# A change to a kernel

A Trainium2 kernel in raw Bass. Each change is traced through the code before it is run; then its result is given, and at the end why.

## The inputs

From the reference program:

~~~python
D_MODEL = 2048
BATCH = 1
SEQ = 256
DEPTH = 1
HEAD_DIM = 128
N_ATT_HEADS = 8
N_KV_GROUPS = 2
HEADS_PER_GROUP = N_ATT_HEADS // N_KV_GROUPS
ATT_WIDTH = N_ATT_HEADS * HEAD_DIM
KV_WIDTH = N_KV_GROUPS * HEAD_DIM
N_CONV_GROUPS = 8
CONV_WIDTH = N_CONV_GROUPS * HEAD_DIM
MIX_WIDTH = ATT_WIDTH + CONV_WIDTH
N_MIX_GROUPS = N_ATT_HEADS + N_CONV_GROUPS
N_BRANCH = 3
CMP_BLOCK = 32
CMP_STRIDE = 16
CMP_HIDDEN = 512
SLC_BLOCK = 64
N_SELECT = 16
WINDOW = 512
Q_BLOCK = 128
CONV_K = 3
PEER_HEADS = 8
N_KEYS = 128
N_EXPERTS = N_KEYS * N_KEYS
PEER_QDIM = 256
PEER_HALF = PEER_QDIM // 2
PEER_TOPK = 16
TOKEN_CHUNK = 128
ALPHA = (2.0 * DEPTH) ** 0.25
BETA = (8.0 * DEPTH) ** -0.25
LN_EPS = 1e-5
RMS_EPS = 1e-6
NEG_INF = -1e30
FORCE_BONUS = 1e4
SPLIT_SIZES = (ATT_WIDTH, KV_WIDTH, KV_WIDTH, KV_WIDTH, KV_WIDTH, KV_WIDTH, KV_WIDTH,
               N_ATT_HEADS * N_BRANCH, CONV_WIDTH, CONV_WIDTH, CONV_WIDTH)
IN_WIDTH = sum(SPLIT_SIZES)
def setup_inputs(seed: int = 0) -> dict:
    key = jax.random.key(seed)
    ks = jax.random.split(key, 24)
    L, D = DEPTH, D_MODEL
    nrm = lambda k, shape, sc: jax.random.normal(k, shape, jnp.float32) * sc
    col_scale = np.concatenate([
        np.ones(ATT_WIDTH), np.ones(KV_WIDTH), np.full(KV_WIDTH, BETA), np.ones(KV_WIDTH),
        np.full(KV_WIDTH, BETA), np.ones(KV_WIDTH), np.full(KV_WIDTH, BETA),
        np.ones(N_ATT_HEADS * N_BRANCH), np.full(CONV_WIDTH, BETA), np.ones(CONV_WIDTH),
        np.ones(CONV_WIDTH)]).astype(np.float32)
    return {
        'x': nrm(ks[0], (BATCH, SEQ, D), 1.0),
        'w_in': nrm(ks[1], (L, D, IN_WIDTH), D ** -0.5) * jnp.asarray(col_scale),
        'cmp_k_pos': nrm(ks[2], (L, CMP_BLOCK, HEAD_DIM), 0.1),
        'cmp_k_w1': nrm(ks[3], (L, CMP_BLOCK * HEAD_DIM, CMP_HIDDEN), (CMP_BLOCK * HEAD_DIM) ** -0.5),
        'cmp_k_b1': nrm(ks[4], (L, CMP_HIDDEN), 0.01),
        'cmp_k_w2': nrm(ks[5], (L, CMP_HIDDEN, HEAD_DIM), CMP_HIDDEN ** -0.5),
        'cmp_v_pos': nrm(ks[6], (L, CMP_BLOCK, HEAD_DIM), 0.1),
        'cmp_v_w1': nrm(ks[7], (L, CMP_BLOCK * HEAD_DIM, CMP_HIDDEN), (CMP_BLOCK * HEAD_DIM) ** -0.5),
        'cmp_v_b1': nrm(ks[8], (L, CMP_HIDDEN), 0.01),
        'cmp_v_w2': nrm(ks[9], (L, CMP_HIDDEN, HEAD_DIM), CMP_HIDDEN ** -0.5),
        'conv_w': nrm(ks[10], (L, CONV_K, CONV_WIDTH), 0.5),
        'head_norm_g': 1.0 + nrm(ks[11], (L, MIX_WIDTH), 0.02),
        'w_out': nrm(ks[12], (L, MIX_WIDTH, D), BETA * MIX_WIDTH ** -0.5),
        'ln1_g': 1.0 + nrm(ks[13], (L, D), 0.02),
        'ln1_b': nrm(ks[14], (L, D), 0.01),
        'w_query': nrm(ks[15], (L, D, PEER_HEADS * PEER_QDIM), D ** -0.5),
        'sub_keys': nrm(ks[16], (L, PEER_HEADS, 2, N_KEYS, PEER_HALF), PEER_HALF ** -0.5),
        'expert_u': nrm(ks[17], (L, N_EXPERTS, D), D ** -0.5),
        'expert_v': nrm(ks[18], (L, N_EXPERTS, D), BETA),
        'ln2_g': 1.0 + nrm(ks[19], (L, D), 0.02),
        'ln2_b': nrm(ks[20], (L, D), 0.01),
    }
def setup_inputs(seed=0):
    import zlib
    import numpy as np
    out = dict(_drawn_inputs(seed))
    spreads = {}
    factors = {'cmp_k_pos': 3.051, 'cmp_k_b1': 31.207, 'cmp_v_b1': 2.96, 'ln2_g': 8.508, 'ln2_b': 16.746}
    for name, (base, spread) in spreads.items():
        noise = np.random.default_rng([zlib.crc32(name.encode()), seed]).standard_normal(out[name].shape)
        drawn = base * np.exp(spread * noise) if base else spread * noise
        out[name] = __import__('jax').numpy.asarray(drawn.astype(out[name].dtype))
    for name, factor in factors.items():
        out[name] = (out[name] * factor).astype(out[name].dtype)
    return out
~~~

## The kernel

This version passes the check below. Parts that the changes do not touch are left out, as marked.

~~~python
import concourse.bass as bass
from concourse import mybir
F32 = mybir.dt.float32
F32R = mybir.dt.float32r
BF16 = mybir.dt.bfloat16
U32 = mybir.dt.uint32
ALU = mybir.AluOpType
ACT = mybir.ActivationFunctionType
AX = mybir.AxisListType
P = 128
D = 2048
SEQ = 256
KC = D // P
HD = 128
NH, NG = 8, 2
R = NH // NG
ATT_W = NH * HD
CONV_W = 1024
KV0 = ATT_W
GATE0 = KV0 + 6 * 256
U0 = GATE0 + 3 * NH
B0 = U0 + CONV_W
C0 = B0 + CONV_W
NCMP = (SEQ - 32) // 16 + 1
CHID = 512
NKEY = 128
TOPK = 16
NU = 16
RU = 8
RV = 7
AHEAD = 4
EARLY_V = 4
PH = 8
V0_PICKS = TOPK * PH
PE_PICKS = V0_PICKS + TOPK
RD = 8
SPLIT = TOPK * NU - 12
HALF = D // 2
FD = 40
FA = 24
ROWS = (NKEY - FD) * NKEY
SUM0_AT = 8
G_TOK = 8
NG_T = P // G_TOK
PICKS = (P, P - 2 * TOPK)
IDS_AT = {(0, 4): 1, (8, 9): 10, (9, 1): 11, (9, 9): 12, (10, 1): 13, (10, 9): 14, (11, 1): 15}
IDS_AT.update({(n, 1): n + 1 for n in range(1, 9)})
HOT0_AT = {178 + 5 * b // 2: b for b in range(NG_T)}
HOT1_AT = {14 * TOPK + 5 + 3 * b // 2: b for b in range(NG_T)}
HTW = SEQ + 2
TCOL = (slice(0, P), slice(P + 2, SEQ + 2))
JOBS = [(0, (0,)), (1, (0,)), (0, (1,)), (1, (1,))] + [(h, (0, 1)) for h in range(2, PH)]
QBANK = (4, 2)
SBANK = (7, 6)
ALPHA = 2.0 ** 0.25
SCALE = HD ** -0.5
LN_EPS = 1e-5
RMS_EPS = 1e-6
MASKED = 1e30
SLOPES = [2.0 ** (-8.0 * (h + 1) / NH) for h in range(NH)]
RING = 6
TILES = 22
KORD = [[0, 1, 2, 3, 8, 9, 10, 11, 4, 5, 6, 7, 12, 13, 14, 15]] + [list(range(KC))] * 3
def item_table():
    order = [("T", t, c) for t in range(2) for c in range(8)]
    for t in range(2, 10):
        for c in range(8):
            order += [("C", 8 * (t - 2) + c), ("T", t, c)]
    order += [("T", t, c) for t in range(10, TILES) for c in range(8)]
    order += [("O", j, i) for j in range(4) for i in range(KC)]
    return order
ORDER = item_table()
ITEM = {key: n for n, key in enumerate(ORDER)}
N_ITEMS = len(ORDER)
def T(t, c):
    return ITEM["T", t, c]
def C(q):
    return ITEM["C", q]
def O(j, i):
    return ITEM["O", j, i]
def done(t):
    return T(t, 7) + 1
def chunk_end(n):
    return T(n // 2, 4 * (n % 2) + 3) + 1 if n < 2 * TILES else O((n - 2 * TILES) // 4, 4 * (n % 4) + 3) + 1
def chunk_loads(n):
    return n // 4 + (n % 4 >= 2)
def kind_of(t):
    return ("c", "c", "K", "V", "Q", "Q", "C", "U", "B", "C", "U", "B", "K", "V", "Q", "Q", "C", "U", "B", "C", "U", "B")[t]
def evicted(t):
    act_tiles = [i for i in range(TILES) if kind_of(i) in "KVQC"]
    dve_tiles = [i for i in range(TILES) if kind_of(i) in "cUB"]
    return ("acc_act", act_tiles.index(t) + 1) if t in act_tiles else ("acc_dve", dve_tiles.index(t) + 1)
TAP_AT = {7: ((8, 2), (8, 3), (8, 4)), 10: ((12, 0), (12, 2), (12, 3)), 17: ((19, 0), (19, 2), (19, 3)),
          20: ((21, 5), (21, 6), (21, 7))}
def build(nc, x, w_in, cmp_k_pos, cmp_k_w1, cmp_k_b1, cmp_k_w2, cmp_v_pos, cmp_v_w1, cmp_v_b1, cmp_v_w2,
          conv_w, head_norm_g, w_out, ln1_g, ln1_b, w_query, sub_keys, expert_u, expert_v, ln2_g, ln2_b, out):
    x_v = x[0].rearrange("(t p) d -> p t d", p=P)
    out_v = out[0].rearrange("(t p) d -> p t d", p=P)
    win_v = w_in[0].rearrange("(k p) c -> p k c", p=P)
    kv_v = w_in[0][:, KV0 + 512:GATE0].rearrange("(k p) (b v g c) -> v g b p k c", p=P, b=2, v=2, g=NG)
    wout_v = w_out[0].rearrange("(k p) c -> p k c", p=P)
    wq_v = w_query[0].rearrange("(k p) c -> p k c", p=P)
    w1_v = [w[0].rearrange("(j p) c -> p j c", p=P) for w in (cmp_k_w1, cmp_v_w1)]
    base = (nc.sbuf_base + 511) // 512 * 512
    top = [base]
    def at(name, shape, dt, offset=None):
        n = 2 if dt is BF16 else 4
        for s in shape[1:]:
            n *= s
        if offset is None:
            offset, top[0] = top[0], top[0] + (n + 31) // 32 * 32
        assert offset + n <= nc.sbuf_usable_end, name
        return nc.alloc_sbuf_tensor_at(name, shape, dt, offset=offset)
    K = 1024
    o_act = top[0]
    act_hi = at("act_hi", [P, KC, SEQ], F32R)
    act_lo = at("act_lo", [P, KC, SEQ], F32R)
    top[0] += 512
    w_hi = at("w_hi", [P, RING, 512], F32R)
    kT1 = at("kT1", [P, 2, SEQ], F32)
    v_sb1 = at("v_sb1", [P, 2, 2, HD], F32)
    o_ring = top[0]
    w_ring = at("w_ring", [P, 4, 8, 256], F32, o_ring)
    oc = o_ring + 16 * K
    top[0] = oc + 128 * K
    xh = at("xh", [P, 2, D], F32, oc + 16 * K)
    mix_hi = at("mix_hi", [P, KC, SEQ], F32R, oc + 32 * K)
    mix_lo = at("mix_lo", [P, KC, SEQ], F32R, oc + 48 * K)
    pos = [oc + 64 * K]
    def tmp(name, shape, dt=F32):
        n = 4
        for s in shape[1:]:
            n *= s
        t = at(name, shape, dt, pos[0])
        pos[0] += (n + 31) // 32 * 32
        assert pos[0] <= oc + 112 * K, name
        return t
    kT = [tmp("kT0", [P, 2, SEQ]), kT1]
    v_sb = [tmp("v_sb0", [P, 2, 2, HD]), v_sb1]
    o_qT = pos[0]
    qT = tmp("qT", [P, R, SEQ])
    sc1 = tmp("sc1", [P, 2, 256])
    sc0 = tmp("sc0", [P, 2, 128])
    scc = tmp("scc", [P, 2, 16])
    pT1 = tmp("pT1", [P, 2, 2, 128])
    pT0 = tmp("pT0", [P, 2, 128])
    pTc = tmp("pTc", [16, 2, 128])
    mx = tmp("mx", [P, 6])
    nmx = tmp("nmx", [P, 6])
    sums = tmp("sums", [P, 6])
    rg = tmp("rg", [P, 6])
    cu = tmp("cu", [P, 2, SEQ + 2])
    dist1 = tmp("dist1", [P, 256])
    dist0 = tmp("dist0", [P, 128])
    distc = tmp("distc", [P, 2, 16])
    validc = tmp("validc", [P, 2, 16])
    nslope = tmp("nslope", [P, NH])
    gates = tmp("gates", [P, NH, 6])
    prow = tmp("prow", [104, P])
    lnrow = tmp("lnrow", [32, P])
    kc_all = tmp("kc_all", [P, 2, 16])
    vc_all = tmp("vc_all", [16, 2, HD])
    ones = tmp("ones", [P, P])
    onerow = tmp("onerow", [1, 32])
    b1row = tmp("b1row", [1, 2, CHID])
    gsig = tmp("gsig", [P, 2, 3 * NH])
# ... lines 167 to 191 left out
    def rtmp(name, shape, dt=F32):
        n = 4
        for s in shape[1:]:
            n *= s
        t = at(name, shape, dt, rpos[0])
        rpos[0] += (n + 31) // 32 * 32
        assert rpos[0] <= oc + 112 * K, name
        return t
# ... lines 200 to 256 left out
    psum_all = nc.alloc_psum_tensor("psum_all", [P, 8, 512], F32)
# ... lines 258 to 268 left out
    S = {n: nc.alloc_semaphore(n) for n in names}
    s_w = [nc.alloc_semaphore(f"s_w{i}") for i in range(4)]
    s_x = [nc.alloc_semaphore(f"s_x{i}") for i in range(4)]
    s_wh = [nc.alloc_semaphore(f"s_wh{i}") for i in range(4)]
    s_w1 = [nc.alloc_semaphore(f"s_w1_{i}") for i in range(5)]
    s_wa = [nc.alloc_semaphore(f"s_wa{i}") for i in range(4)]
    s_wb = [nc.alloc_semaphore(f"s_wb{i}") for i in range(4)]
    s_u = [nc.alloc_semaphore(f"s_u{i}") for i in range(RU)]
    s_v = [nc.alloc_semaphore(f"s_v{i}") for i in range(RV)]
    s_d = [nc.alloc_semaphore(f"s_d{i}") for i in range(RD)]
    def bview(i, *shape):
        n = 1
        for s in shape:
            n *= s
        names_ = "abc"[:len(shape)]
        if len(shape) == 1:
            return bank[i][:, 0:n]
        return bank[i][:, 0:n].rearrange("p (%s) -> p %s" % (" ".join(names_), " ".join(names_)),
                                         **dict(zip(names_, shape)))
    def raw_item(n):
        key = ORDER[n]
        if key[0] == "C":
            return w1_ring[:, key[1] // 2 % 5, key[1] % 2, :]
        if key[0] == "O":
            return wo_ring[:, key[2] // 4, key[2] % 4, :]
        t, c = key[1:]
        return w_ring[:, (2 * t + c // 4) % 4, 2 * (c % 4):2 * (c % 4) + 2, :].rearrange("p k c -> p (k c)")
    def same_bank_before(n):
        before = [m for m in range(n) if JOBS[m][0] % 2 == JOBS[n][0] % 2]
        return before[-1] + 1 if before else 0
    def gb_count(n):
        return sum(1 for h, ts in JOBS[:n + 1] if 0 in ts)
    def query_done(n):
        h, ts = JOBS[n]
        if h % 2 and 1 in ts:
            return "wq_used", 2 * h + 2
        return "q_mm", sum(1 for g, us in JOBS[:n + 1] if not (g % 2 and 1 in us))
# ... lines 306 to 309 left out
        def load_x(q):
            sp.dma_start(xh[:, :, 512 * q:512 * q + 512], x_v[:, :, 512 * q:512 * q + 512]).then_inc(s_x[q], 16)
# ... lines 312 to 333 left out
        def load_wq(j, q):
            for n in range(2):
                sp.dma_start(wq_ring[j % 2][:, q, 2 * n:2 * n + 2, :],
                             wq_v[:, 4 * q + 2 * n:4 * q + 2 * n + 2, 512 * j:512 * j + 512]
                             ).then_inc((s_wa, s_wb)[j % 2][q], 16)
# ... lines 339 to 347 left out
                    sp.wait_ge(S["y_conv"], 4)
                    sp.wait_ge(S["norm_mm"], 8)
                    load_wq(0, r)
        sp.wait_ge(S["slot_used"], N_ITEMS)
        sp.dma_start(ln_b[:, :], ln1_b.partition_broadcast(P).rearrange("p a d -> p (a d)")).then_inc(S["s_lnb"], 16)
        for q in range(3):
            load_wq(1, q)
        sp.wait_ge(S["h1_ok"], 1)
        load_wq(1, 3)
        for j in range(2, 4):
            for q in range(4):
                sp.wait_ge(S["wq_used"], 4 * (j - 2) + q + 1)
                load_wq(j, q)
        for f in range(FD):
            if f < RD:
                sp.wait_ge(S["dots_done"], TOPK * NU - RU + f + 1)
            else:
                sp.wait_ge(S["dense_used"], f - RD + 1)
            first = ROWS + NKEY * f
            sp.dma_start(u_slot[f % RD][:, :], expert_v[0][first:first + NKEY, :]).then_inc(s_d[f % RD], 16)
        sp.wait_ge(S["dots_done"], TOPK * NU)
        for row, src in ((ln2g_sb, ln2_g), (ln2b_sb, ln2_b)):
            sp.dma_start(row[:, :], src.partition_broadcast(P).rearrange("p a d -> p (a d)")
                         ).then_inc(S["s_ln2row"], 16)
        sp.wait_ge(S["final_ok"], 1)
        last = TOPK * NU - 1
        sp.wait_ge(s_v[last % RV], 16 * (last // RV + 1))
        sp.dma_start(out_v[:, 0, :], y0[:, :]).then_inc(S["s_out"], 16)
        for q in range(4):
            sp.wait_ge(S["final_ok"], q + 2)
            sp.dma_start(out_v[:, 1, 512 * q:512 * q + 512], xh[:, 1, 512 * q:512 * q + 512]).then_inc(S["s_out"], 16)
        sp.wait_ge(S["s_out"], 16 * 5)
    @block.gpsimd
    def _(pool):
        nc.gpsimd.memset(ident[:, :], 0.0)
        pool.drain()
        nc.gpsimd.affine_select(out=ident[:, :], in_=ident[:, :], compare_op=ALU.not_equal, fill=1.0,
                                base=0, pattern=[[-1, P]], channel_multiplier=1).then_inc(S["s_ident"], 1)
        small = [
            (prow[40:72, :], cmp_k_pos[0]),
            (prow[72:104, :], cmp_v_pos[0]),
            (prow[0:24, :], conv_w[0].rearrange("j (b c) -> (j b) c", c=P)),
            (prow[24:40, :], head_norm_g[0].rearrange("(b c) -> b c", c=P)),
            (lnrow[0:16, :], ln1_g[0].rearrange("(b c) -> b c", c=P)),
            (lnrow[16:32, :], ln1_b[0].rearrange("(b c) -> b c", c=P)),
            (b1row[0:1, 0, :], cmp_k_b1),
            (b1row[0:1, 1, :], cmp_v_b1),
        ]
        for dst, src in small:
            pool.dma_start(dst, src).then_inc(S["s_small"], 16)
        nc.gpsimd.memset(blk_hl[:, :, :, 30:32].bitcast(F32), 0.0)
        nc.gpsimd.memset(gw_hl[:, :, 24:32].bitcast(F32), 0.0)
        nc.gpsimd.memset(ones[:, :], 1.0 / HD)
        nc.gpsimd.memset(onerow[:, :], 1.0)
        nc.gpsimd.memset(eps[:, 0:1], RMS_EPS)
        nc.gpsimd.memset(eps[:, 1:2], LN_EPS)
        nc.gpsimd.memset(cu[:, :, :], 0.0)
        nc.gpsimd.memset(scc[:, :, :], 0.0)
        nc.gpsimd.memset(validc[:, :, :], 1.0)
        nc.gpsimd.memset(kc_all[:, :, :], 0.0)
        for h in range(NH):
            nc.gpsimd.memset(nslope[:, h:h + 1], -SLOPES[h])
        kw = dict(allow_small_or_imprecise_dtypes=True)
        nc.gpsimd.iota(iota_key[:, :], [[1, NKEY]], base=0, channel_multiplier=0, **kw)
        nc.gpsimd.iota(iota_row[:, :], [[1, FD]], base=NKEY - FD, channel_multiplier=0, **kw)
        nc.gpsimd.iota(dist1[:, :], [[-1, 256]], base=128, channel_multiplier=1, **kw)
        nc.gpsimd.iota(dist0[:, :], [[-1, 128]], base=0, channel_multiplier=1, **kw)
        nc.gpsimd.iota(distc[:, :, :], [[128, 2], [-16, 16]], base=0, channel_multiplier=1, **kw)
        pool.drain()
        nc.gpsimd.tensor_scalar(distc[:, :, :], distc[:, :, :], -15.5, None, ALU.add)
        nc.gpsimd.affine_select(out=dist1[:, :], in_=dist1[:, :], compare_op=ALU.is_ge, fill=MASKED,
                                base=128, pattern=[[-1, 256]], channel_multiplier=1)
        nc.gpsimd.affine_select(out=dist0[:, :], in_=dist0[:, :], compare_op=ALU.is_ge, fill=MASKED,
                                base=0, pattern=[[-1, 128]], channel_multiplier=1)
        pool.drain()
        nc.gpsimd.affine_select(out=distc[:, :, :], in_=distc[:, :, :], compare_op=ALU.is_ge, fill=MASKED,
                                base=-31, pattern=[[128, 2], [-16, 16]], channel_multiplier=1)
        nc.gpsimd.affine_select(out=validc[:, :, :], in_=validc[:, :, :], compare_op=ALU.is_ge, fill=0.0,
                                base=-31, pattern=[[128, 2], [-16, 16]], channel_multiplier=1)
        pool.drain()
        pool.nop().then_inc(S["s_const"], 1)
        def load_w1(i):
            if i >= 5:
                pool.wait_ge(S["lo_done"], C(2 * (i - 5) + 1) + 1)
            pool.dma_start(w1_ring[:, i % 5, :, :], w1_v[i // 16][:, 2 * (i % 16):2 * (i % 16) + 2, :]
                           ).then_inc(s_w1[i % 5], 16)
        pool.wait_ge(s_w[2], 32)
        for i in range(3):
            load_w1(i)
        pool.dma_start(gw[:, :, :], win_v[:, :, GATE0:GATE0 + 24]).then_inc(S["s_gw"], 16)
        for i in range(3, 8):
            load_w1(i)
        for kv in range(2):
            pool.dma_start(w2[:, kv, :, :], (cmp_k_w2, cmp_v_w2)[kv][0].rearrange("(m p) d -> p m d", p=P)
                           ).then_inc(S["s_cw2"], 16)
        for i in range(8, 32):
            load_w1(i)
        pool.wait_ge(S["lo_done"], C(63) + 1)
        pool.dma_start(ln_g[:, :], ln1_g.partition_broadcast(P).rearrange("p a d -> p (a d)")).then_inc(S["s_lnrow"], 16)
        pool.wait_ge(S["slot_used"], done(21))
        pool.dma_start(skeys[:, :, :], sub_keys[0].rearrange("h c n d -> n (h c) d")).then_inc(S["s_skeys"], 16)
        def gather_u(n, k):
            m = TOPK * n + k
            if k == 0:
                pool.wait_ge(S["ids_ok"], n + 2 if n else 1)
            if m == 8:
                pool.wait_ge(S["ids_ok"], 2)
            if 2 <= m <= 6:
                pool.wait_ge(S["t1_mm"], min(m - 1, 4))
            if m >= RU:
                pool.wait_ge(S["dots_done"], m - RU + 1)
            nc.gpsimd.indirect_dma_start(out=u_slot[m % RU][:, :], out_offset=None, in_=expert_u[0],
                                         in_offset=bass.IndirectOffsetOnAxis(ap=eid[:, n, k:k + 1], axis=0)
                                         ).then_inc(s_u[m % RU], 16)
        def gather_v(n, k):
            m = TOPK * n + k
            if m == 0:
                pool.wait_ge(S["wq_used"], 12)
            if m == EARLY_V:
                pool.wait_ge(S["wq_used"], 16)
            if RV <= m < PE_PICKS + RV:
                pool.wait_ge(S["v_used"], m - RV + 1)
            if m >= PE_PICKS + RV:
                pool.wait_ge(S["v_dve"], m - RV - PE_PICKS + 1)
                if m - RV >= SPLIT:
                    pool.wait_ge(S["v_left"], m - RV - SPLIT + 1)
            src = bass.IndirectOffsetOnAxis(ap=eid[:, n, k:k + 1], axis=0)
            if n < NU - 2:
                nc.gpsimd.indirect_dma_start(out=v_slot[m % RV][:, :], out_offset=None, in_=expert_v[0], in_offset=src,
                                             bounds_check=ROWS - 1, oob_is_err=False).then_inc(s_v[m % RV], 16)
            else:
                nc.gpsimd.indirect_dma_start(out=v_slot[m % RV][:, :], out_offset=None, in_=expert_v[0], in_offset=src
                                             ).then_inc(s_v[m % RV], 16)
        for m in range(TOPK * AHEAD):
            gather_u(m // TOPK, m % TOPK)
            if m == TOPK * AHEAD - 9:
                for k in range(EARLY_V):
                    gather_v(0, k)
        sent = TOPK * AHEAD
        for m in range(EARLY_V, TOPK * NU):
            while sent < min(TOPK * NU, TOPK * AHEAD + (m + 1) * 5 // 4):
                gather_u(sent // TOPK, sent % TOPK)
                sent += 1
            if m == PE_PICKS:
                while sent < TOPK * NU:
                    gather_u(sent // TOPK, sent % TOPK)
                    sent += 1
            gather_v(m // TOPK, m % TOPK)
    @block.tensor
    def _(pe):
        def t_slot(t, c):
            n = T(t, c)
            pe.wait_ge(S["lo_done"], n + 1)
            r = n % RING
            for kk in range(2):
                k = 2 * c + kk
                for b in range(2):
                    o = bank[t % 2][:, 256 * b:256 * b + 256]
                    half = slice(128 * b, 128 * b + 128)
                    if kind_of(t) != "V":
                        w = slice(256 * kk + 128 * b, 256 * kk + 128 * b + 128)
                        pairs = ((w_hi[:, r, w], act_hi[:, k, :]), (w_hi[:, r, w], act_lo[:, k, :]),
                                 (w_lo[:, r, w], act_hi[:, k, :]))
                    else:
                        w = slice(256 * kk, 256 * kk + 256)
                        pairs = ((act_hi[:, k, half], w_hi[:, r, w]), (act_hi[:, k, half], w_lo[:, r, w]),
                                 (act_lo[:, k, half], w_hi[:, r, w]))
                    for i, (st, mv) in enumerate(pairs):
                        ins = nc.tensor.matmul(o, st, mv, start=(k == 0 and b == 0 and i == 0),
                                               stop=(k == KC - 1 and i == 2), skip_group_check=True)
            ins.then_inc(S["slot_used"], 1)
        def transpose_unit(u):
            if u % 2 == 0:
                pe.wait_ge(s_x[u // 2], 16)
            if u >= 4:
                pe.wait_ge(S["tr_lo"], u - 3)
            for kk in range(2):
                for t in range(2):
                    col = 128 * (2 * u + kk)
                    ins = nc.tensor.transpose(bank[4 + u % 4][:, 256 * kk + 128 * t:256 * kk + 128 * t + 128],
                                              xh[:, t, col:col + 128], ident[:, :])
            ins.then_inc(S["tr_done"], 1)
        def c_slot(q):
            n = C(q)
            kv, j = divmod(q, 32)
            acc = bank[(2, 4)[kv]]
            if j == 0:
                pe.wait_ge(S["blk_ready"], kv + 1)
            pe.wait_ge(S["lo_done"], n + 1)
            nc.tensor.matmul(acc[0:62, :], blk_hl[:, kv, j, 0:62], w_hi[:, n % RING, :], start=(j == 0), stop=False,
                             skip_group_check=True)
            nc.tensor.matmul(acc[0:30, :], blk_hl[:, kv, j, 0:30], w_lo[:, n % RING, :], start=False, stop=False,
                             skip_group_check=True).then_inc(S["slot_used"], 1)
            if j == 31:
                nc.tensor.matmul(acc[0:30, :], onerow[0:1, 0:30], b1row[0:1, kv, :], start=False, stop=False,
                                 skip_group_check=True).then_inc(S["hid_mm"], 1)
        def hid_sum(kv):
            pe.wait_ge(S["hraw_ok"], kv + 1)
            nc.tensor.matmul(bank[(2, 4)[kv]][0:30, :], ident[0:62, 32:62], hraw[0:62, kv, :], start=False, stop=True,
                             skip_group_check=True).then_inc(S["hsum_mm"], 1)
        def hid_transposes():
            pe.wait_ge(S["hid_ready"], 2)
            for kv in range(2):
                for m in range(4):
                    o = bank[5][:, 128 * kv + 32 * m:128 * kv + 32 * m + 30]
                    ins = nc.tensor.transpose(o, hid[0:30, kv, 128 * m:128 * m + 128], ident[0:30, 0:30])
            ins.then_inc(S["hidT_mm"], 1)
        def compressed():
            pe.wait_ge(S["hidT_ok"], 1)
            pe.wait_ge(S["s_cw2"], 32)
            for m in range(4):
                nc.tensor.matmul(bank[6][:, 0:30], w2[:, 0, m, :], hidT[:, 0, m, 0:30], start=(m == 0), stop=(m == 3))
            for g in range(NG):
                for m in range(4):
                    ins = nc.tensor.matmul(bank[7][0:NCMP, 128 * g:128 * g + 128], hidT[:, 1, m, 15 * g:15 * g + 15],
                                           w2[:, 1, m, :], start=(m == 0), stop=(m == 3))
            ins.then_inc(S["cmp_mm"], 1)
        def gate_logits():
            pe.wait_ge(S["gw_ready"], 1)
            for k in range(KC):
                nc.tensor.matmul(bank[3][0:56, 0:SEQ], gw_hl[:, k, 0:56], act_hi[:, k, :], start=(k == 0), stop=False,
                                 skip_group_check=True)
                ins = nc.tensor.matmul(bank[3][0:24, 0:SEQ], gw_hl[:, k, 0:24], act_lo[:, k, :], start=False,
                                       stop=(k == KC - 1), skip_group_check=True)
            ins.then_inc(S["gate_mm"], 1)
        def gate_transposes():
            pe.wait_ge(S["graw_ok"], 1)
            for t in range(2):
                ins = nc.tensor.transpose(bank[7][:, 64 * t:64 * t + 56], g_raw[0:56, 128 * t:128 * t + 128], ident[0:56, 0:56])
            ins.then_inc(S["gateT_mm"], 1)
        def score(g, r):
            if r == 0 and g == 0:
                pe.wait_ge(S["cmp_ok"], 1)
                pe.wait_ge(S["s_const"], 1)
            if r == 0 and g:
                pe.wait_ge(S["rms_ok"], 4)
            if r % 2 == 0:
                pe.wait_ge(S["acc_act"], evicted(4 + 10 * g + r // 2)[1])
            for b in range(2):
                nc.tensor.matmul(bank[2][:, 256 * b:256 * b + 256], qT[:, r, 128:256], kT[g][:, b, :],
                                 start=True, stop=True)
            for b in range(2):
                nc.tensor.matmul(bank[3][:, 128 * b:128 * b + 128], qT[:, r, 0:128], kT[g][:, b, 0:128],
                                 start=True, stop=True)
            for t in range(2):
                ins = nc.tensor.matmul(bank[3][:, 256 + 16 * t:272 + 16 * t], qT[:, r, 128 * t:128 * t + 128],
                                       kc_all[:, g, :], start=True, stop=True)
            ins.then_inc(S["qk_done"], 1)
        def transpose_probs(g, r):
            pe.wait_ge(S["probs_ready"], R * g + r + 1)
            for b in range(2):
                for c in range(2):
                    nc.tensor.transpose(bank[4][:, 256 * b + 128 * c:256 * b + 128 * c + 128],
                                        sc1[:, b, 128 * c:128 * c + 128], ident[:, :])
            for b in range(2):
                nc.tensor.transpose(bank[5][:, 128 * b:128 * b + 128], sc0[:, b, :], ident[:, :])
            for t in range(2):
                ins = nc.tensor.transpose(bank[5][0:16, 256 + 128 * t:384 + 128 * t], scc[:, t, :], ident[:, :])
            ins.then_inc(S["pt_done"], 1)
        def attend(g, r):
            pe.wait_ge(S["pt_act"], R * g + r + 1)
            pe.wait_ge(S["pt_dve"], R * g + r + 1)
            if R * g + r:
                pe.wait_ge(S["y_att"], R * g + r)
            parts0 = [(v_sb[g][:, 0, b, :], pT0[:, b, :]) for b in range(2)]
            parts0.append((vc_all[0:NCMP, g, :], pTc[0:NCMP, 0, :]))
            parts1 = [(v_sb[g][:, c, b, :], pT1[:, b, c, :]) for b in range(2) for c in range(2)]
            parts1.append((vc_all[0:NCMP, g, :], pTc[0:NCMP, 1, :]))
            for t, parts in ((0, parts0), (1, parts1)):
                for n, (vv, pp) in enumerate(parts):
                    ins = nc.tensor.matmul(bank[6][:, 128 * t:128 * t + 128], vv, pp,
                                           start=(n == 0), stop=(n == len(parts) - 1))
            ins.then_inc(S["o_done"], 1)
        def mean_square(n, ready):
            pe.wait_ge(S["squared"], ready)
            nc.tensor.matmul(bank[2 + n][:, :], ones[:, :], sq[:, 2 * n:2 * n + 2, :].rearrange("p a t -> p (a t)"),
                             start=True, stop=True).then_inc(S["norm_mm"], 1)
# ... lines 625 to 635 left out
        def t1_item(i):
            ins = nc.tensor.matmul(bank[1][:, :], mixr[:, i, :], wo_ring[:, i // 4, i % 4, :], start=(i == 0),
                                   stop=(i == KC - 1))
            if i % 4 == 3:
                ins.then_inc(S["t1_mm"], 1)
        def transpose_row(t, k0, k1, b):
            for k in range(k0, k1):
                ins = nc.tensor.transpose(bank[b][:, 128 * (k - k0):128 * (k - k0) + 128],
                                          xh[:, t, 128 * k:128 * k + 128], ident[:, :])
            ins.then_inc(S["yt_mm"], 1)
# ... lines 646 to 681 left out
        def spin(count):
            for _ in range(count):
                nc.tensor.matmul(bank[3][:, 0:P], ident[:, :], ident[:, :], start=True, stop=True)
# ... lines 685 to 788 left out
        def transpose_stats(t, b):
            pe.wait_ge(S["std_ok"], t + 1)
            pe.wait_ge(S["mean_ok"], t + 1)
            nc.tensor.transpose(bank[b][0:2, 0:P], st2[:, t, :], ident[:, :]).then_inc(S["st_mm"], 1)
# ... lines 793 to 819 left out
        def pick_transposes(t):
            pe.wait_ge(S["coef_ok"], (PH, NU - 2)[t])
            n = PICKS[t]
            units = slice(PH * t, PH * t + n // TOPK)
            for i, src in enumerate((b_id[:, 0, units, :], b_id[:, 1, units, :], b_val[:, units, :])):
                ins = nc.tensor.transpose(bank[(2, 6)[t]][0:n, P * i:P * i + P], src.rearrange("p n k -> p (n k)"), ident[:, :])
            ins.then_inc(S["pick_mm"], 1)
# ... lines 827 to 837 left out
        def dense_mm(t, f):
            src = dense0[:, f, :] if t == 0 else dense1[f >= FA][:, f - FA * (f >= FA), :]
            for q in range(4):
                ins = nc.tensor.matmul(bank[(4 if t == 0 else 0) + q][:, :], src, u_slot[f % RD][:, 512 * q:512 * q + 512],
                                       start=(t == 0 and f == 0), stop=(f == FD - 1 and (t == 0 or q >= 2)))
                if f == FD - 1 and (t == 0 or q >= 2):
                    ins.then_inc(S[("t0_sum", "t1_sum")[t]], 1)
            if t and f < FD - RD:
                ins.then_inc(S["dense_used"], 1)
# ... lines 847 to 895 left out
    def _(act):
        at_item = [0]
        def hi_to(end):
            while at_item[0] < end:
                n = at_item[0]
                key = ORDER[n]
# ... lines 902 to 914 left out
        def transpose_hi(u):
            act.wait_ge(S["tr_done"], u + 1)
            nc.scalar.activation(act_hi[:, 2 * u:2 * u + 2, :], bview(4 + u % 4, 2, SEQ), ACT.Copy
                                 ).then_inc(S["tr_hi"], 1)
        def tile_out(t, dst, src, scale=1.0):
            act.wait_ge(S["slot_used"], done(t))
            nc.scalar.activation(dst, src, ACT.Copy, scale=scale).then_inc(S["acc_act"], 1)
# ... lines 922 to 934 left out
        def block_hi(kv):
            act.wait_ge(S["blk_raw"], kv + 1)
            nc.scalar.activation(blk_hl[:, kv, :, 0:30], blk[:, :, :], ACT.Copy).then_inc(S["blk_hi_ok"], 1)
        def hidden_raw(kv):
            act.wait_ge(S["hid_mm"], kv + 1)
            nc.scalar.activation(hraw[0:62, kv, :], bank[(2, 4)[kv]][0:62, :], ACT.Copy).then_inc(S["hraw_ok"], 1)
        def hidden(kv):
            act.wait_ge(S["hsum_mm"], kv + 1)
            nc.scalar.activation(hid[0:30, kv, :], bank[(2, 4)[kv]][0:30, :], ACT.Gelu_apprx_tanh
                                 ).then_inc(S["hid_ready"], 1)
# ... lines 945 to 959 left out
        def probs_out(g, r):
            act.wait_ge(S["pt_done"], R * g + r + 1)
            nc.scalar.activation(pT1[:, :, :, :].rearrange("p b c t -> p (b c t)"), bank[4][:, :], ACT.Copy
                                 ).then_inc(S["pt_act"], 1)
        def att_out(g, r):
            act.wait_ge(S["o_done"], R * g + r + 1)
            if g and r == 0:
                act.wait_ge(S["mix_ready"], 1)
            nc.scalar.activation(y_sb[:, r, :], bank[6][:, 0:SEQ], ACT.Copy).then_inc(S["y_att"], 1)
        def square(n, convs):
            if convs:
                act.wait_ge(S["y_conv"], convs)
            else:
                act.drain()
            nc.scalar.activation(sq[:, 2 * n:2 * n + 2, :], y_sb[:, 2 * n:2 * n + 2, :], ACT.Square
                                 ).then_inc(S["squared"], 1)
        def log_rms(n, count):
            act.wait_ge(S["norm_mm"], count)
            nc.scalar.activation(sq[:, 2 * n:2 * n + 2, :], bview(2 + n, 2, SEQ), ACT.Ln, bias=eps[:, 0:1])
        def inverse_rms(n):
            nc.scalar.activation(sq[:, 2 * n:2 * n + 2, :], sq[:, 2 * n:2 * n + 2, :], ACT.Exp, scale=-0.5
                                 ).then_inc(S["rms_ok"], 1)
        def table_of(func):
            act.drain()
            nc.scalar.activation(warm[:, :], eps[:, 0:1], func)
        def mix_att(g):
            act.wait_ge(S["mixf_ready"], (1, 2)[g])
            nc.scalar.activation(mix_hi[:, R * g:R * g + R, :], y_sb[:, 0:4, :], ACT.Copy).then_inc(S["mix_hi_ok"], 1)
        def mix_conv(g, b0, b1, count):
            act.wait_ge(S["mixf_ready"], count)
            nc.scalar.activation(mix_hi[:, NH + R * g + b0:NH + R * g + b1, :], y_sb[:, 4 + b0:4 + b1, :], ACT.Copy
                                 ).then_inc(S["mix_hi_ok"], 1)
# ... lines 992 to 1065 left out
        hi_to(O(0, 3))
        log_rms(1, 7)
        act.drain()
        hi_to(O(0, 4))
        inverse_rms(0)
        hi_to(O(0, 5))
        inverse_rms(2)
        hi_to(O(0, 6))
        inverse_rms(1)
        hi_to(O(0, 7))
        square(3, 4)
        hi_to(O(0, 8))
        mix_att(1)
        hi_to(O(0, 9))
        mix_conv(1, 0, 2, 2)
        table_of(ACT.Ln)
        hi_to(O(0, 12))
        log_rms(3, 8)
        act.drain()
        hi_to(O(0, 13))
        inverse_rms(3)
        hi_to(O(0, 14))
        mix_conv(1, 2, 4, 3)
        for n in range(4):
            hi_to(O(1, 4 + n))
            act.wait_ge(S["sk_mm"], n + 1)
            nc.scalar.activation(skT[:, 4 * n:4 * n + 4, :].rearrange("p a n -> p (a n)"), bank[2 + n][:, :],
                                 ACT.Copy).then_inc(S["sk_ok"], 1)
        hi_to(N_ITEMS)
        nc.scalar.activation(ident_a[:, :], ident[:, :], ACT.Copy, scale=ALPHA)
        table_of(ACT.Sqrt)
        def row_out(t, k0, k1, b, ready):
            act.wait_ge(S["yt_mm"], ready)
            for k in range(k0, k1):
                ins = nc.scalar.activation(hT[:, k, TCOL[t]], bank[b][:, 128 * (k - k0):128 * (k - k0) + 128], ACT.Copy,
                                           scale=lncol[:, k:k + 1])
            ins.then_inc(S["hT_act"], 1)
        def root_of(t):
            act.wait_ge(S["var_ok"], t + 1)
            nc.scalar.activation(st2[:, t, 1:2], lnmv[:, t, 1:2], ACT.Sqrt, bias=eps[:, 1:2]).then_inc(S["std_ok"], 1)
        def stats_out(t, b):
            act.wait_ge(S["st_mm"], t + 1)
            nc.scalar.activation(stT[0:2, t, :], bank[b][0:2, 0:P], ACT.Copy).then_inc(S["stT_ok"], 1)
        def query_out(n):
            h, ts = JOBS[n]
            b = h % 2
            cols = slice(0 if 0 in ts else P + 2, SEQ + 2 if 1 in ts else P + 2)
            sem, count = query_done(n)
            act.wait_ge(S[sem], count)
            nc.scalar.activation(qp[:, b, :, cols], psum_all[:, QBANK[b]:QBANK[b] + 2, cols], ACT.Copy
                                 ).then_inc(S["qp_ok"], 1)
        def gb_out(n):
            b = JOBS[n][0] % 2
            act.wait_ge(S["gb_mm"], gb_count(n))
            nc.scalar.activation(gb[0:2, b, :].rearrange("p (c n) -> p c n", c=2),
                                 psum_all[0:2, QBANK[b]:QBANK[b] + 2, 384:512], ACT.Copy).then_inc(S["gb_ok"], 1)
        def score_out(n):
            h, ts = JOBS[n]
            act.wait_ge(S["score_mm"], n + 1)
            if h == 3:
                act.wait_ge(S["h1_ok"], 1)
            nc.scalar.activation(scores[:, 2 * h + ts[0]:2 * h + ts[-1] + 1, :, :],
                                 bview(SBANK[h % 2], 2, 2, NKEY)[:, ts[0]:ts[-1] + 1, :, :], ACT.Copy
                                 ).then_inc(S["score_ok"], 1)
        row_out(0, 12, 14, 3, 4)
        root_of(0)
        query_out(0)
        stats_out(0, 6)
        gb_out(0)
        score_out(0)
        def expo_gate(n):
            act.wait_ge(S["ids_ok"], n + 2)
            nc.scalar.activation(b_val[:, n, :], b_val[:, n, :], ACT.Exp, bias=n_max[:, n:n + 1],
                                 scale=lnrs[:, n // PH:n // PH + 1], accum_out=g_sum[:, n:n + 1]).then_inc(S["exp_ok"], 1)
        def gelu_unit(n):
            act.wait_ge(S["dots_done"], TOPK * (n + 1))
            nc.scalar.activation(u_dot[:, n, :], u_dot[:, n, :], ACT.Gelu_apprx_tanh).then_inc(S["gelu_ok"], 1)
        def diagonals(n):
            act.wait_ge(S["coef_ok"], n + 1)
            if n >= 2:
                act.wait_ge(S["v_used"], TOPK * (n - 1))
            for k in range(TOPK):
                ins = nc.scalar.activation(diag[:, n % 2, k, :], ident[:, :], ACT.Copy, scale=gate[:, n, k:k + 1])
            ins.then_inc(S["diag_ok"], 1)
        def root(t):
            act.wait_ge(S["var2_ok"], t + 1)
            nc.scalar.activation(l2rs[:, t:t + 1], l2mv[:, t, 1:2], ACT.Sqrt, bias=eps2[:, 0:1]
                                 ).then_inc(S["std2_ok"], 1)
        query_out(1)
        gb_out(1)
        score_out(1)
        for j in range(4):
            row_out(1, 4 * j, 4 * j + 4, j % 2, 6 + j)
        root_of(1)
        stats_out(1, 0)
        for n in range(2, len(JOBS)):
            query_out(n)
            if 0 in JOBS[n][1]:
                gb_out(n)
            score_out(n)
            if n in (5, 7, 8):
                expo_gate((5, 7, 8).index(n))
                gelu_unit((5, 7, 8).index(n))
        def picks_out(t):
            act.wait_ge(S["pick_mm"], t + 1)
            n = PICKS[t]
            if t:
                nc.scalar.activation(pickT[0:n, 0, 1, :], bank[6][0:n, P:2 * P], ACT.Copy, scale=-1.0)
            nc.scalar.activation(pickT[0:n, t, :, :].rearrange("p a t -> p (a t)"), bank[(2, 6)[t]][0:n, 0:3 * P], ACT.Copy
                                 ).then_inc(S["pick_ok"], 1)
        def key_rows(b):
            g, n = NG_T + b, PICKS[1]
            act.wait_ge(S["dense_mm"], g - 1)
            for i in range(G_TOK):
                nc.scalar.activation(hot2[0:n, g % 2, i, :], iota_key[0:n, :], ACT.Abs,
                                     bias=pickT[0:n, 0, 1, G_TOK * b + i:G_TOK * b + i + 1])
            act.drain()
            nc.scalar.activation(hot2[0:n, g % 2, :, :], hot2[0:n, g % 2, :, :], ACT.Relu, bias=iota_key[0:n, 1:2], scale=-1.0
                                 ).then_inc(S["key_ok"], 1)
        def dense_out(t, b):
            g = NG_T * t + b
            act.wait_ge(S["dense_mm"], g + 1)
            cols = slice(G_TOK * b, G_TOK * b + G_TOK)
            src = bview(4 * t + g % 2, G_TOK, FD).rearrange("p t f -> p f t")
            if t == 0:
                nc.scalar.activation(dense0[:, :, cols], src, ACT.Copy
                                     ).then_inc(S["dense_ok"], 1)
            else:
                nc.scalar.activation(dense1[0][:, :, cols], src[:, 0:FA, :], ACT.Copy)
                nc.scalar.activation(dense1[1][:, :, cols], src[:, FA:FD, :], ACT.Copy
                                     ).then_inc(S["dense_ok"], 1)
        def unit(n):
            expo_gate(n)
            gelu_unit(n)
        act.wait_ge(S["eps2_ok"], 1)
        unit(3)
        diagonals(0)
        diagonals(1)
        unit(4)
        diagonals(2)
        unit(5)
        diagonals(3)
        unit(6)
        unit(7)
        diagonals(4)
        unit(8)
        diagonals(5)
        unit(9)
        diagonals(6)
        picks_out(0)
        unit(10)
        for b in range(NG_T):
            if b == 2:
                diagonals(7)
            if b in (5, 11):
                unit(11 + b // 11)
            if b == 11:
                diagonals(8)
            dense_out(0, b)
        act.wait_ge(S["t0_part"], 1)
        for q in range(4):
            ins = nc.scalar.activation(sum0[:, 512 * q:512 * q + 512], bank[4 + q][:, :], ACT.Copy)
        ins.then_inc(S["part_ok"], 1)
        unit(13)
        picks_out(1)
        expo_gate(14)
        expo_gate(15)
        for b in range(NG_T):
            if b == 8:
                gelu_unit(14)
            if b % 2 == 0:
                if b == 0:
                    act.drain()
                key_rows(b + 1)
            dense_out(1, b)
        gelu_unit(15)
        act.wait_ge(S["coef_ok"], NU)
        act.wait_ge(S["dense_used"], SUM0_AT + 1)
        for k in range(SPLIT % TOPK, TOPK):
            ins = nc.scalar.activation(diag[:, 1, k, :], ident[:, :], ACT.Copy, scale=gate[:, NU - 1, k:k + 1])
        ins.then_inc(S["diag_ok"], NU - PH - 1)
        for t in range(2):
            root(t)
    @block.vector
    def _(dve):
        V = nc.vector
        at_item = [0]
        def lo_to(end):
            while at_item[0] < end:
                n = at_item[0]
                dve.wait_ge(S["hi_done"], n + 1)
                V.tensor_tensor(w_lo[:, n % RING, :], raw_item(n), w_hi[:, n % RING, :].bitcast(F32), ALU.subtract
                                ).then_inc(S["lo_done"], 1)
                at_item[0] += 1
        def transpose_lo(u):
            dve.wait_ge(S["tr_hi"], u + 1)
            V.tensor_tensor(act_lo[:, 2 * u:2 * u + 2, :], bview(4 + u % 4, 2, SEQ),
                            act_hi[:, 2 * u:2 * u + 2, :].bitcast(F32), ALU.subtract).then_inc(S["tr_lo"], 1)
        def blocks(kv):
            dve.wait_ge(S["slot_used"], done(kv))
            for g in range(NG):
                for hh in range(2):
                    src = bank[kv][:, 256 * g + 16 * hh:256 * g + 16 * hh + 240].rearrange("p (n s) -> p s n", s=16)
                    add = params[:, 40 + 32 * kv + 16 * hh:56 + 32 * kv + 16 * hh].unsqueeze(2).to_broadcast([P, 16, NCMP])
                    V.tensor_tensor(blk[:, 16 * hh:16 * hh + 16, 15 * g:15 * g + 15], src, add, ALU.add)
            dve.drain().then_inc(S["blk_raw"], 1)
            dve.drain().then_inc(S["acc_dve"], 1)
        def blocks_lo(kv):
            dve.wait_ge(S["blk_hi_ok"], kv + 1)
            V.tensor_tensor(blk_hl[:, kv, :, 32:62], blk[:, :, :], blk_hl[:, kv, :, 0:30].bitcast(F32), ALU.subtract
                            ).then_inc(S["blk_ready"], 1)
            dve.drain()
        def bias(g, r):
            dve.wait_ge(S["qk_done"], R * g + r + 1)
            sl = nslope[:, R * g + r:R * g + r + 1]
            V.scalar_tensor_tensor(sc1[:, :, :], dist1[:, :].unsqueeze(1).to_broadcast([P, 2, 256]), sl,
                                   bview(2, 2, 256), ALU.mult, ALU.add)
            V.scalar_tensor_tensor(sc0[:, :, :], dist0[:, :].unsqueeze(1).to_broadcast([P, 2, 128]), sl,
                                   bview(3, 2, 128), ALU.mult, ALU.add)
            V.scalar_tensor_tensor(scc[:, :, 0:NCMP], distc[:, :, 0:NCMP], sl,
                                   bank[3][:, 256:288].rearrange("p (t n) -> p t n", t=2)[:, :, 0:NCMP],
                                   ALU.mult, ALU.add)
            dve.drain()
            V.tensor_reduce(mx[:, 0:2], sc1[:, :, :], AX.X, ALU.max)
            V.tensor_reduce(mx[:, 2:4], sc0[:, :, :], AX.X, ALU.max)
            V.tensor_reduce(mx[:, 4:6], scc[:, :, 0:NCMP], AX.X, ALU.max)
            dve.drain()
            V.tensor_scalar(nmx[:, :], mx[:, :], -1.0, None, ALU.mult).then_inc(S["biased"], 1)
        def scale(g, r):
            dve.wait_ge(S["exps"], R * g + r + 1)
            V.reciprocal(rg[:, :], sums[:, :])
            V.tensor_tensor(scc[:, :, 0:NCMP], scc[:, :, 0:NCMP], validc[:, :, 0:NCMP], ALU.mult)
            dve.drain()
            V.tensor_tensor(rg[:, :], rg[:, :], gates[:, R * g + r, :], ALU.mult)
            dve.drain()
            V.tensor_tensor(sc1[:, :, :], sc1[:, :, :], rg[:, 0:2].unsqueeze(2).to_broadcast([P, 2, 256]), ALU.mult)
            V.tensor_tensor(sc0[:, :, :], sc0[:, :, :], rg[:, 2:4].unsqueeze(2).to_broadcast([P, 2, 128]), ALU.mult)
            V.tensor_tensor(scc[:, :, 0:NCMP], scc[:, :, 0:NCMP],
                            rg[:, 4:6].unsqueeze(2).to_broadcast([P, 2, NCMP]), ALU.mult
                            ).then_inc(S["probs_ready"], 1)
        def probs_out(g, r):
            dve.wait_ge(S["pt_done"], R * g + r + 1)
            V.tensor_copy(pT0[:, :, :], bview(5, 2, 128))
            V.tensor_copy(pTc[0:16, :, :], bank[5][0:16, 256:512].rearrange("p (t n) -> p t n", t=2)
                          ).then_inc(S["pt_dve"], 1)
        def conv_in(t):
            dve.wait_ge(S["slot_used"], done(t))
            dve.wait_ge(S["acc_act"], evicted(t - 1)[1])
            V.tensor_tensor(cu[:, :, 2:SEQ + 2], bview(t % 2, 2, SEQ), c_sb[:, :, :], ALU.mult
                            ).then_inc(S["acc_dve"], 1)
            dve.drain()
        def conv_tap(t, tap):
            g, pair = (t - 2) // 10, (t - 2) % 10 // 8
            for b in range(2):
                w = params[:, 8 * tap + R * g + 2 * pair + b:8 * tap + R * g + 2 * pair + b + 1]
                if tap == 0:
                    V.tensor_scalar(cv[:, b, :], cu[:, b, 0:SEQ], w, None, ALU.mult)
                else:
                    V.scalar_tensor_tensor(cv[:, b, :], cu[:, b, tap:tap + SEQ], w, cv[:, b, :], ALU.mult, ALU.add)
            dve.drain()
        def conv_out(t):
            pair = (t - 2) % 10 // 9
            dve.wait_ge(S["slot_used"], done(t))
            V.tensor_tensor(y_sb[:, 4 + 2 * pair:6 + 2 * pair, :], bview(t % 2, 2, SEQ), cv[:, :, :], ALU.mult)
            dve.drain().then_inc(S["acc_dve"], 1)
            dve.drain().then_inc(S["y_conv"], 1)
        def normed(g, n, count):
            dve.wait_ge(S["rms_ok"], count)
            for b in range(2 * n, 2 * n + 2):
                col = 24 + NH * (b // 4) + R * g + b % 4
                V.scalar_tensor_tensor(y_sb[:, b, :], y_sb[:, b, :], params[:, col:col + 1], sq[:, b, :],
                                       ALU.mult, ALU.mult)
        def lo_att(g, count):
            dve.wait_ge(S["mix_hi_ok"], count)
            V.tensor_tensor(mix_lo[:, R * g:R * g + R, :], y_sb[:, 0:4, :], mix_hi[:, R * g:R * g + R, :].bitcast(F32),
                            ALU.subtract)
        def lo_conv(g, b0, b1, count):
            dve.wait_ge(S["mix_hi_ok"], count)
            c = NH + R * g
            V.tensor_tensor(mix_lo[:, c + b0:c + b1, :], y_sb[:, 4 + b0:4 + b1, :], mix_hi[:, c + b0:c + b1, :].bitcast(F32),
                            ALU.subtract)
# ... lines 1347 to 1450 left out
        def row_t0(j):
            dve.wait_ge(S["yt_mm"], j + 1)
            V.tensor_tensor(hT[:, 4 * j:4 * j + 4, TCOL[0]], bview((2, 3, 2)[j], 4, P),
                            lncol[:, 4 * j:4 * j + 4].unsqueeze(2).to_broadcast([P, 4, P]), ALU.mult
                            ).then_inc(S["hT_dve"], 1)
        def mix_raw(k0, k1):
            V.tensor_tensor(mixr[:, k0:k1, :], mix_hi[:, k0:k1, P:SEQ].bitcast(F32), mix_lo[:, k0:k1, P:SEQ].bitcast(F32),
                            ALU.add)
# ... lines 1459 to 1477 left out
        def last_row(t):
            cols = xh[:, t, 1536:2048]
            V.scalar_tensor_tensor(cols, cols, ALPHA, bank[t][:, :], ALU.mult, ALU.add).then_inc(S["row3_ok"], 1)
            dve.drain()
            V.bn_stats(lnst[:, t, 3, :], cols)
        def mean_of(t):
            dve.drain()
            V.bn_aggr(lnmv[:, t, :], lnst[:, t, :, :])
            dve.drain().then_inc(S["var_ok"], 1)
            V.tensor_scalar(st2[:, t, 0:1], lnmv[:, t, 0:1], -1.0, None, ALU.mult).then_inc(S["mean_ok"], 1)
        def inverse_std(t):
            dve.wait_ge(S["std_ok"], t + 1)
            V.reciprocal(lnrs[:, t:t + 1], st2[:, t, 1:2])
            dve.drain()
        def token_major(t, half):
            if half == 0:
                V.scalar_tensor_tensor(xh[:, t, :], xh[:, t, :], lnmv[:, t, 0:1], ln_g[:, :], ALU.subtract, ALU.mult)
            else:
                V.scalar_tensor_tensor(xh[:, t, :], xh[:, t, :], lnrs[:, t:t + 1], ln_b[:, :], ALU.mult, ALU.add)
            dve.drain()
# ... lines 1498 to 1594 left out
        def dot(n, k):
            m = TOPK * n + k
            dve.wait_ge(s_u[m % RU], 16 * (m // RU + 1))
            V.scalar_tensor_tensor(u_slot[m % RU][:, :], u_slot[m % RU][:, :], 1.0, xh[:, n // PH, :], ALU.mult, ALU.mult,
                                   accum_out=u_dot[:, n, k:k + 1]).then_inc(S["dots_done"], 1)
        def gates_of(n):
            dve.wait_ge(S["exp_ok"], n + 1)
            V.reciprocal(g_inv[:, n:n + 1], g_sum[:, n:n + 1])
            dve.wait_ge(S["gelu_ok"], n + 1)
            dve.drain()
            V.scalar_tensor_tensor(b_val[:, n, :], u_dot[:, n, :], g_inv[:, n:n + 1], b_val[:, n, :], ALU.mult, ALU.mult)
            dve.drain()
            V.scalar_tensor_tensor(gate[:, n, :], b_id[:, 0, n, :], float(NKEY - FD) if n < NU - 2 else float(NKEY),
                                   b_val[:, n, :], ALU.is_lt, ALU.mult).then_inc(S["coef_ok"], 1)
# ... lines 1609 to 1624 left out
        def add_row(m):
            n, k = divmod(m, TOPK)
            dve.wait_ge(s_v[m % RV], 16 * (m // RV + 1))
            V.scalar_tensor_tensor(xh[:, 1, :], v_slot[m % RV][:, :], gate[:, n, k:k + 1], xh[:, 1, :], ALU.mult, ALU.add)
            dve.drain().then_inc(S["v_dve"], 1)
        def add_right(m):
            n, k = divmod(m, TOPK)
            dve.wait_ge(s_v[m % RV], 16 * (m // RV + 1))
            V.scalar_tensor_tensor(xh[:, 1, HALF:D], v_slot[m % RV][:, HALF:D], gate[:, n, k:k + 1], xh[:, 1, HALF:D],
                                   ALU.mult, ALU.add)
            dve.drain().then_inc(S["v_dve"], 1)
        def stats_of(t):
            dve.drain()
            V.bn_aggr(l2mv[:, t, :], l2st[:, t, :, :])
            dve.drain().then_inc(S["var2_ok"], 1)
        def root_inverse(t):
            dve.wait_ge(S["std2_ok"], t + 1)
            V.reciprocal(l2rs[:, t:t + 1], l2rs[:, t:t + 1])
            dve.drain()
# ... lines 1644 to 1714 left out
_INS = ['x', 'w_in', 'cmp_k_pos', 'cmp_k_w1', 'cmp_k_b1', 'cmp_k_w2', 'cmp_v_pos', 'cmp_v_w1', 'cmp_v_b1',
        'cmp_v_w2', 'conv_w', 'head_norm_g', 'w_out', 'ln1_g', 'ln1_b', 'w_query', 'sub_keys', 'expert_u',
        'expert_v', 'ln2_g', 'ln2_b']
def kernel(**inputs):
# ... lines 1719 to 1724 left out
    for name in _INS:
        a = _np.ascontiguousarray(inputs[name])
        arrays[f"in_{name}_dram"] = a
        args.append(nc.dram_tensor(f"in_{name}_dram", a.shape, _mybir.dt.from_np(a.dtype), kind="ExternalInput").ap())
    out = nc.dram_tensor("out_0_dram", (1, SEQ, D), _mybir.dt.float32, kind="ExternalOutput").ap()
# ... lines 1730 to 1733 left out
~~~

## The check

Each version is built for the chip and then run in the instruction-level simulator with its race detector on. The run must end, and the outputs must be finite and agree with the reference within bounds. A version can fail by a data race, a semaphore race, a deadlock, NaN or inf, wrong values, a read of memory that it has not written, or a refusal by the build. The simulator fills memory that was never written with NaN and refuses most reads of bytes that still belong to an earlier tile.

## Change 1, to the kernel above

~~~diff
--- before.py
+++ after.py
@@ -28,7 +28,7 @@
 NU = 16
 RU = 8
 RV = 7
-AHEAD = 4
+AHEAD = 3
 EARLY_V = 4
 PH = 8
 V0_PICKS = TOPK * PH
@@ -480,12 +480,12 @@
                                              ).then_inc(s_v[m % RV], 16)
         for m in range(TOPK * AHEAD):
             gather_u(m // TOPK, m % TOPK)
-            if m == TOPK * AHEAD - 9:
+            if m == TOPK * AHEAD - 1:
                 for k in range(EARLY_V):
                     gather_v(0, k)
         sent = TOPK * AHEAD
         for m in range(EARLY_V, TOPK * NU):
-            while sent < min(TOPK * NU, TOPK * AHEAD + (m + 1) * 5 // 4):
+            while sent < min(TOPK * NU, TOPK * AHEAD + (m + 1) * 4 // 3):
                 gather_u(sent // TOPK, sent % TOPK)
                 sent += 1
             if m == PE_PICKS:
~~~

### Trace

1. The diff, in order.
   - Hunk 1: `AHEAD` goes from 4 to 3, so `TOPK * AHEAD` goes from 64 to 48. This is the number of expert_u gathers issued on the Pool queue before the mixed loop.
   - Hunk 2a: the early `gather_v(0, k)` for k = 0..3 follows u gather m = 47 (`TOPK * AHEAD - 1`). Before, it followed m = 55.
   - Hunk 2b: the lead becomes `48 + (m + 1) * 4 // 3` instead of `64 + (m + 1) * 5 // 4`. It touches u_slot (8 slots), v_slot (7 slots), s_u, s_v, `dots_done`, `ids_ok`, `wq_used` and `v_used`. No shape or new operand appears.

2. Slot arithmetic. `gather_u` still uses `m % RU` with `dots_done >= m - RU + 1`, so u 47 goes to slot 7 after 40 dots. Each m is issued once and in ascending order, so `dot` finds `16 * (m // RU + 1)` on the same semaphore. `sent` starts at 48 and joins without gap. The u stream keeps its slots.

3. Can the prologue stall? Gathers 0..47 need at most `dots_done` 40, `t1_mm` 4 and ids of units 0, 1 and 2. The table has unit 1 at (0,4) and unit 2 at (1,1), before dot 32. Then `gather_v(0, 0)` waits `wq_used` 12, the release of head 5, which is job 7. Up to that job ACT runs `gelu_unit(0)` and `gelu_unit(1)`, needing 16 and 32 dots, both covered by 48 gathers. Nothing printed stops it; `query_mm` is partly left out.

4. The first v gathers are issued with only 40 dots known complete, where the old place implied 48. Does v_slot 0..3 lie on bytes that some earlier reader still holds? The printed guard is `if m == 0: pool.wait_ge(S["wq_used"], 12)`, and it stays. The v_slot addresses are in lines left out, so this remains unsettled.

5. The mixed loop by hand:
   - m = 4: 5 * 4 // 3 = 6, so u 48..53 go out (sent 54). `gather_v(4)` waits `wq_used` 16. Job 9 on ACT comes after `gelu_unit(2)`, which wants `dots_done` 48. Those gathers were sent, so this wait can be met.
   - m = 5: sent 56. m = 6: sent 57. Neither v gather has a slot wait, as 5 and 6 are below RV = 7.
   - m = 7: 8 * 4 // 3 = 10, so sent 58. `gather_v(7)` meets `if RV <= m < PE_PICKS + RV: pool.wait_ge(S["v_used"], m - RV + 1)`, which is `v_used >= 1`.

6. Who can raise `v_used` to 1 when u gathers 58 and up are not issued? The increment is in lines left out, but `diagonals(n)` waits `v_used >= TOPK * (n - 1)` before rewriting `diag[:, n % 2]`. So `v_used` counts picks consumed with those diagonals, and pick 0 needs the diagonals of unit 0, announced by `diag_ok`.

7. ACT program order before that increment is `act.wait_ge(S["eps2_ok"], 1)`, `unit(3)`, `diagonals(0)`. `unit(3)` calls `gelu_unit(3)`, which has `act.wait_ge(S["dots_done"], TOPK * (n + 1))`, i.e. 64. The Trainium skill's PSUM page states that the ScalarE queue is strict FIFO, and the wait blocks the same stream, so `diagonals(0)` cannot pass it.

8. `dots_done` rises only in `dot`, once per m. Dot 58 waits `s_u[2]` at 16 * 8 = 128. Gathers on that slot so far are m = 2, 10, ..., 50, seven of them, giving 112. So `dots_done` stops at 58, short of 64. The cycle is: Pool waits for `v_used` 1, PE for the diagonals, ACT for dot 64, DVE for u gather 58, which stands behind Pool's wait.

9. Could another path issue 58..63? The only flush is at `m == PE_PICKS` (144), far behind m = 7. The 8-slot ring is not the obstacle: `gather_u(58)` would need 51 dots, which are done. For comparison, the old loop had sent 64 + 10 = 74 at m = 7, above 64, so the passing code meets `unit(3)`.

10. Remaining places. At m = 143 the new bound is 48 + 192 = 240, against 244 before; then the flush to 256 comes at m = 144. At m = 255 all were sent long ago. The late waits `v_dve` and `v_left` keep their counts. None of these is reached.

11. Weighing. The cycle of step 8 does not depend on timing: 58 gathers issued against 64 needed holds on every schedule. The earlier v gathers of step 4 are an open address question only. Forecast: the run is expected to stop in a deadlock at `gather_v(0, 7)`, with `dots_done` at 58.

Verdict before the run: it deadlocks (chance of passing: 3 in 100).

### Result

The version deadlocked.

~~~text
DeadlockException: Deadlock detected!
simulate(): machine quiescent with 19 timeline(s) still parked — deadlock:
  core 0 I-10842: parked on SemWait { wait: SyncWait { sync_type: semaphore, id: 227, ant_name: Some("s_u2"), wait_mode: sem_ge_imm, wait_value: Some(128), wait_reg: None }, receive_overhead_ns: 7 }
  core 0 I-413: parked on SemWait { wait: SyncWait { sync_type: semaphore, id: 177, ant_name: Some("dots_done"), wait_mode: sem_ge_imm, wait_value: Some(249), wait_reg: None }, receive_overhead_ns: 0 }
  core 0 I-6570: parked on SemWait { wait: SyncWait { sync_type: semaphore, id: 180, ant_name: Some("diag_ok"), wait_mode: sem_ge_imm, wait_value: Some(1), wait_reg: None }, receive_overhead_ns: 12 }
  core 0 I-886: parked on SemWait { wait: SyncWait { sync_type: semaphore, id: 181, ant_name: Some("v_used"), wait_mode: sem_ge_imm, wait_value: Some(1), wait_reg: None }, receive_overhead_ns: 8 }
  core 0 I-9061: parked on SemWait { wait: SyncWait { sync_type: semaphore, id: 177, ant_name: Some("dots_done"), wait_mode: sem_ge_imm, wait_value: Some(64), wait_reg: None }, receive_overhead_ns: 8 }
[cut]
~~~

## Why change 1 failed

Another version passed the same check. Against the failing version:

~~~diff
--- before.py
+++ after.py
@@ -1198,8 +1198,8 @@
             expo_gate(n)
             gelu_unit(n)
         act.wait_ge(S["eps2_ok"], 1)
+        diagonals(0)
         unit(3)
-        diagonals(0)
         diagonals(1)
         unit(4)
         diagonals(2)
~~~

The shortened lead closes a cycle over four engines.

By v pick 7 Pool has sent 48 + 8 * 4 // 3 = 58 u gathers, m = 0..57. `gather_v` then blocks on `v_used` >= 1 (I-886). PE, which raises `v_used`, waits for `diag_ok` >= 1 (I-6570). ACT would raise it in `diagonals(0)`, but that call stands behind `unit(3)`, whose `gelu_unit(3)` waits for `dots_done` >= 64 (I-9061). DVE is parked on `s_u2` >= 128 (I-10842): dot 58 needs the eighth gather on that slot, and seven give 112. Gather 58 comes later in Pool's own program.

The rule is in the code: a wait must not need an increment that its own engine, or one waiting on it, issues later. In the original kernel the lead gave 64 + 10 = 74 gathers by then, so `unit(3)` could finish.

The repair puts `diagonals(0)` before `unit(3)`. PE can then consume the first picks, and Pool reaches u 63 before `gather_v` of pick 11, whose predecessor needs only `v_used` 4. This removes the cycle; the shorter lead stays.

A chip would hang too: the counts depend on no timing, and the Trainium skill's hang page names an unsatisfiable set of semaphore waits as a cause.

The trace in hindsight. The forecast was right, and by the real cause. Steps 5 to 8 decided it: 58 gathers sent, `v_used` 1, `dots_done` 64 and 16 * 8 = 128 on `s_u[2]` against 112 all recount and match the parked waits. Every step's numbers hold.

Step 6 inferred from `diagonals` that `v_used` depends on `diag_ok`, since the increment is left out; the parked wait on `diag_ok` >= 1 is likely PE's and supports it. Step 3 rested partly on `query_mm`; Pool's arrival at the `v_used` wait shows that the prologue finished.

Step 4's doubt about the early v gathers is not settled by the deadlock. The passing version keeps the same early place and met no reported race, which settles it for the simulator only.

To carry over. When a prefetch lead on one queue is shortened, count the gathers issued before each slot wait on that queue, and compare the count with every completion the freeing chain demands in program order on the other engines.
